# A change to a kernel

A Trainium2 kernel in raw Bass for eight cores. Each change is traced through the code before it is run; then its result is given, and at the end why.

## The inputs

From the reference program:

~~~python
D_MODEL = 2048
BATCH = 1
SEQ = 256
DEPTH = 1
CHUNK = 64
Q_BLOCK = 128
EPS = 1e-6
MLA_HEADS = 8
MLA_NOPE = 128
MLA_ROPE = 64
MLA_V = 128
MLA_Q_LORA = 512
MLA_KV_LORA = 512
ROPE_THETA = 10000.0
MLA_WIDTH = MLA_HEADS * MLA_V
POOL_WINDOWS = (2, 4, 8, 16)
POOL_GROUPS = 4
POOL_GROUP_W = 256
POOL_WIDTH = POOL_GROUPS * POOL_GROUP_W
GLA_HEADS = 4
GLA_DK = 128
GLA_DV = 256
GLA_GATE_RANK = 16
GLA_GATE_TAU = 16.0
GLA_QK_WIDTH = GLA_HEADS * GLA_DK
GLA_WIDTH = GLA_HEADS * GLA_DV
N_BRANCH = 3
BRANCH_WIDTH = 1024
SPLIT_SIZES = (MLA_Q_LORA, MLA_KV_LORA, MLA_ROPE, MLA_WIDTH,
               POOL_WIDTH, POOL_WIDTH,
               GLA_QK_WIDTH, GLA_QK_WIDTH, GLA_WIDTH,
               GLA_GATE_RANK, GLA_WIDTH,
               N_BRANCH * D_MODEL)
N_IN = sum(SPLIT_SIZES)
kernel_name = "hybrid_mla_pool_gla_gated_merge"
_drawn_inputs = setup_inputs
def setup_inputs(seed: int = 0) -> dict:
    key = jax.random.key(seed)
    ks = jax.random.split(key, 16)
    f32 = jnp.float32
    def nrm(k, shape, fan_in):
        return jax.random.normal(k, shape, f32) * (fan_in ** -0.5)
    def gain(k, shape):
        return 1.0 + 0.02 * jax.random.normal(k, shape, f32)
    return {
        "x": jax.random.normal(ks[0], (BATCH, SEQ, D_MODEL), f32),
        "positions": jnp.broadcast_to(jnp.arange(SEQ, dtype=jnp.int32)[None, :], (BATCH, SEQ)),
        "norm_g": gain(ks[1], (DEPTH, D_MODEL)),
        "w_in": nrm(ks[2], (DEPTH, D_MODEL, N_IN), D_MODEL),
        "b_merge": 0.02 * jax.random.normal(ks[3], (DEPTH, N_BRANCH, D_MODEL), f32),
        "mla_q_norm": gain(ks[4], (DEPTH, MLA_Q_LORA)),
        "mla_kv_norm": gain(ks[5], (DEPTH, MLA_KV_LORA)),
        "mla_w_uq": nrm(ks[6], (DEPTH, MLA_Q_LORA, MLA_HEADS * (MLA_NOPE + MLA_ROPE)), MLA_Q_LORA),
        "mla_w_ukv": nrm(ks[7], (DEPTH, MLA_KV_LORA, MLA_HEADS * (MLA_NOPE + MLA_V)), MLA_KV_LORA),
        "pool_w": nrm(ks[8], (DEPTH, POOL_GROUPS, POOL_GROUP_W, POOL_GROUP_W), POOL_GROUP_W),
        "pool_scale": gain(ks[9], (DEPTH, POOL_WIDTH)),
        "gla_w_gate": nrm(ks[10], (DEPTH, GLA_GATE_RANK, GLA_QK_WIDTH), GLA_GATE_RANK),
        "gla_b_gate": 0.02 * jax.random.normal(ks[11], (DEPTH, GLA_QK_WIDTH), f32),
        "gla_norm": gain(ks[12], (DEPTH, GLA_WIDTH)),
        "w_branch": nrm(ks[13], (DEPTH, N_BRANCH, BRANCH_WIDTH, D_MODEL), BRANCH_WIDTH),
        "w_out": nrm(ks[14], (DEPTH, D_MODEL, D_MODEL), D_MODEL),
        "final_norm": gain(ks[15], (D_MODEL,)),
    }
def setup_inputs(seed=0):
    import zlib
    import numpy as np
    out = dict(_drawn_inputs(seed))
    spreads = {}
    factors = {'norm_g': 3.685,
     'b_merge': 8.0,
     'mla_q_norm': 50.145,
     'mla_kv_norm': 48.646,
     'pool_scale': 95.559,
     'gla_b_gate': 41.222,
     'gla_norm': 200.0,
     'final_norm': 20.689}
    for name, (base, spread) in spreads.items():
        noise = np.random.default_rng([zlib.crc32(name.encode()), seed]).standard_normal(out[name].shape)
        drawn = base * np.exp(spread * noise) if base else spread * noise
        out[name] = __import__('jax').numpy.asarray(drawn.astype(out[name].dtype))
    for name, factor in factors.items():
        out[name] = (out[name] * factor).astype(out[name].dtype)
    return out
~~~

## The kernel

This version passes the check below. Parts that the changes do not touch are left out, as marked.

~~~python
from contextlib import ExitStack
import numpy as np
import concourse.bass as bass
from concourse import mybir
from concourse.alu_op_type import AluOpType as ALU
ACT = mybir.ActivationFunctionType
F32 = mybir.dt.float32
I32 = mybir.dt.int32
AX_X = mybir.AxisListType.X
CORES = 8
P = 128
D = 2048
SEQ = 256
TB = SEQ // P
OWN = SEQ // CORES
G4 = P // OWN
CHUNK = 64
EPS = 1e-6
HEADS, NOPE, ROPE, DV = 8, 128, 64, 128
HALF = ROPE // 2
QW = NOPE + ROPE
LORA = 512
G_HEADS, G_DK, G_DV, G_RANK, G_TAU = 4, 128, 256, 16, 16.0
WINDOWS = (2, 4, 8, 16)
GROUPS = 4
WIDTH = 1024
NEG = -1e30
KT = D // P
LT = LORA // P
NCOL = 512
SMALL = ROPE + G_RANK
C_Q, C_KV, C_KROPE, C_ZA = 0, LORA, 2 * LORA, 2 * LORA + ROPE
C_UB = C_ZA + WIDTH
C_ZB = C_UB + WIDTH
C_QC = C_ZB + WIDTH
C_VC = C_QC + 2 * LORA
C_LR = C_VC + WIDTH
C_ZC = C_LR + G_RANK
C_GATES = C_ZC + WIDTH
RING = 22528
LANDINGS = 16
PAIRED = ("branch0", "branch1", "branch2", "out")
W_COLS = C_VC - C_ZA
G_COLS = WIDTH + 3 * D
W_UB, W_ZB, W_Q, W_K = C_UB - C_ZA, C_ZB - C_ZA, C_QC - C_ZA, C_QC + LORA - C_ZA
G_GATES = WIDTH
SLOTS = {"lat": (4, 4, 2 * LORA), "w": (KT, 1, W_COLS), "g": (KT, 1, G_COLS), "vc": (8, 2, WIDTH), "uq": (4, 1, HEADS * QW),
         "uk": (1, HEADS, LORA), "uv": (2, 2, WIDTH), "pool": (1, 2 * GROUPS, 256), "out": (7, 2, D), "last": (2, 1, D)}
for _n in range(3):
    SLOTS[f"branch{_n}"] = (4, 2, D)
def _all(name):
    return [(name, k) for k in range(SLOTS[name][0])]
def _some(name, first, end):
    return [(name, k) for k in range(first, end)]
STREAM = (_all("lat") + _some("w", 0, 3) + _all("uq") + _some("w", 3, 5) + _all("uk") + _some("w", 5, KT) + _some("g", 0, 2) + _all("pool")
          + _some("g", 2, 3) + _all("uv") + _some("g", 3, KT) + [s for name in ("vc", "branch1", "branch0", "branch2", "out", "last") for s in _all(name)])
AT = {slot: n for n, slot in enumerate(STREAM)}
def ring_places():
    sizes = [SLOTS[name][1] * SLOTS[name][2] for name, _ in STREAM]
    places, room_after, head = [], [], 0
    for s, size in enumerate(sizes):
        if head + size > RING:
            head = 0
        older = [n for n in range(s) if places[n] < head + size and head < places[n] + sizes[n]]
        room_after.append(max(older[-1] + 1 if older else 0, s - LANDINGS + 1, 0))
        places.append(head)
        head += size
    return places, room_after
PLACE, ROOM_AFTER = ring_places()
K_ID, K_FREQ, K_CAUSAL = 0, P, P + HALF
K_BAND = K_CAUSAL + TB * OWN
K_END = K_BAND + P
R_BIAS, R_FNORM, R_POOL, R_GLA = 0, 3 * NCOL, 4 * NCOL, 4 * NCOL + 256
R_END = R_GLA + 256
M_RNE = 12582912.0
TWO_PI = 2 * np.pi
def _top(x, bits):
    m, e = np.frexp(x)
    return float(np.ldexp(np.round(np.ldexp(m, bits)), int(e) - bits))
# ... lines 80 to 82 left out
TURNS = []
# ... lines 84 to 87 left out
def token_order(core):
    return (np.arange(SEQ) + (core + 1) * OWN) % SEQ
def shape_constants(core):
    c = np.zeros((P, K_END), np.float32)
# ... lines 92 to 94 left out
    tok = token_order(core)
    own = tok[-OWN:]
    causal = (tok[:, None] <= own[None, :]).astype(np.float32)
    c[:, K_CAUSAL:K_CAUSAL + TB * OWN] = causal.reshape(TB, P, OWN).transpose(1, 0, 2).reshape(P, TB * OWN)
    near = tok[P:]
    for g, w in enumerate(WINDOWS):
        count = np.minimum(own + 1, w).astype(np.float32)
        inside = (near[:, None] <= own[None, :]) & (near[:, None] > own[None, :] - w)
        c[:, K_BAND + g * OWN:K_BAND + (g + 1) * OWN] = inside / count[None, :] - (near[:, None] == own[None, :])
    return c
def chunk_mask(core):
    tok = token_order(core)
    return np.where(tok // CHUNK <= tok[-1] // CHUNK, 0.0, NEG).astype(np.float32)[None]
def trunk_kernel(nc, x, positions, consts, mask, rows, spread, gains, gate_w, small_w, w_in, mla_w_uq, mla_w_ukT, mla_w_uv,
                 pool_w, w_branch, w_out, out):
    w_in_d = w_in.rearrange("(t p) n -> p t n", p=P)
    source = {
        "lat": w_in_d[:, :, 0:2 * LORA], "w": w_in_d[:, :, C_ZA:C_VC], "g": w_in_d[:, :, C_ZC:C_ZC + G_COLS], "vc": w_in_d[:, :, C_VC:C_VC + WIDTH],
        "uq": mla_w_uq.rearrange("(t p) n -> p t n", p=P),
        "uk": mla_w_ukT, "uv": mla_w_uv.rearrange("(t p) n -> p t n", p=P),
        "pool": pool_w.rearrange("g (t p) n -> p (g t) n", p=P), "out": w_out.rearrange("(k p t) n -> p k (t n)", p=P, t=2),
        "last": w_out[D - 2 * P:D, :].rearrange("(p t) n -> p t n", t=2),
    }
    for n in range(3):
        source[f"branch{n}"] = w_branch[n].rearrange("(k p t) n -> p k (t n)", p=P, t=2)
    with ExitStack() as ctx:
        def sb(name, shape, dt=F32):
            return ctx.enter_context(nc.sbuf_tensor(name, shape, dt))[tuple(slice(None) for _ in shape)]
        def sem(name):
            return ctx.enter_context(nc.semaphore(name))
# ... lines 125 to 132 left out
        glaT = h_all[:, 0:KT * P].rearrange("p (k t) -> p k t", k=KT)
# ... lines 134 to 136 left out
        q_lat, q_latT, mix_latT, soft = (head_mem[:, n * WIDTH:(n + 1) * WIDTH] for n in range(4))
# ... lines 138 to 140 left out
        mix_latT = mix_latT.rearrange("p (k q) -> p k q", k=LT)
# ... lines 142 to 152 left out
        N_ANG = 3 * HALF
# ... lines 154 to 170 left out
        za, zb, zc = sb("za", [P, 256]), sb("zb", [P, 256]), sb("zc", [P, 256])
        pooled, pooledT = sb("pooled", [P, 256]), sb("pooledT", [P, 2, P])
        lr_tok = pooled[:, 0:TB * G_RANK].rearrange("p (b r) -> p b r", b=TB)
        ya, yb, yc = sb("ya", [P, 256]), sb("yb", [P, 256]), sb("yc", [P, 256])
        yaT, ybT, ycT = sb("yaT", [P, 2, P]), sb("ybT", [P, 2, P]), sb("ycT", [P, 2, P])
# ... lines 176 to 191 left out
        peak, neg_peak, row_sum, row_inv = stat[:, 12:14], stat[:, 14:16], stat[:, 16:18], stat[:, 18:20]
# ... lines 193 to 196 left out
        bank = [ctx.enter_context(nc.psum_tensor(f"bank{k}", [P, NCOL], F32))[:, :] for k in range(8)]
        slot_landed = [sem(f"slot_landed{k}") for k in range(LANDINGS)]
        x_landed = [sem(f"x_landed{k}") for k in range(TB)]
        slot_used, const_landed, rows_landed = (sem("slot_used"), sem("const_landed"), sem("rows_landed"))
# ... lines 201 to 206 left out
        pool_mixed, poolT_done, za_done, zb_silu = (sem("pool_mixed"), sem("poolT_done"), sem("za_done"), sem("zb_silu"))
        zb_done, zc_silu, zc_done, angle_step = (sem("zb_done"), sem("zc_silu"), sem("zc_done"), sem("angle_step"))
# ... lines 209 to 219 left out
        lat_mixed, mix_latT_done, scores_ready = (sem("lat_mixed"), sem("mix_latT_done"), sem("scores_ready"))
        scores_done, peak_done, probs_done, inv_done = (sem("scores_done"), sem("peak_done"), sem("probs_done"), sem("inv_done"))
        probs_turned, probsT_done, ya_done = (sem("probs_turned"), sem("probsT_done"), sem("ya_done"))
        ya_turned, yaT_done, pooled_done = (sem("ya_turned"), sem("yaT_done"), sem("pooled_done"))
        pooled_turned, pooledT_done, yb_done = (sem("pooled_turned"), sem("pooledT_done"), sem("yb_done"))
        yb_turned, ybT_done, qc_done, k_dec_done = (sem("yb_turned"), sem("ybT_done"), sem("qc_done"), sem("k_dec_done"))
        qc_turned, q_dec_done, coef_ready, coef_done = (sem("qc_turned"), sem("q_dec_done"), sem("coef_ready"), sem("coef_done"))
        gla_mixed, glaT_done, o_ssq, o_ms, o_rstd = (sem("gla_mixed"), sem("glaT_done"), sem("o_ssq"), sem("o_ms"), sem("o_rstd"))
# ... lines 228 to 232 left out
        lr_turned = sem("lr_turned")
        def group(j):
            return slice(j * OWN, (j + 1) * OWN)
        MERGE_ORDER = (1, 0, 2)
        KR_BANKS = (3, 6)
        K_BANKS, QC_BANK = (3, 6), 7
        ZC_BANK, GATE_BANKS = 4, (5, 6, 7)
        LINEAR_BANK = 3
        VC_BANK, YC_BANK, OUT_BANK = 0, 4, 5
        BRANCH_BANK = (1, 2, 3)
        block = ctx.enter_context(nc.Block())
        @block.sync
        def _(sp):
# ... lines 246 to 248 left out
            for s, (name, k) in enumerate(STREAM):
                n, kts, cols = SLOTS[name]
                if ROOM_AFTER[s]:
                    sp.wait_ge(slot_used, ROOM_AFTER[s])
                dst, src = ring[:, PLACE[s]:PLACE[s] + kts * cols], source[name]
                if name in PAIRED:
# ... lines 255 to 261 left out
        def _(pe):
            mm = nc.tensor.matmul
            def slot(name, k):
                n, kts, cols = SLOTS[name]
                s = AT[name, k]
                pe.wait_ge(slot_landed[s % LANDINGS], 16 * (s // LANDINGS + 1))
                return ring[:, PLACE[s]:PLACE[s] + kts * cols].rearrange("p (t n) -> p t n", t=kts)
            def project_slot(name, k, dst, width, stationary, opened=False):
                n, kts, cols = SLOTS[name]
                w = slot(name, k)
                for t in range(kts):
                    kt = k * kts + t
                    for j in range(G4):
                        last = mm(dst[group(j), 0:width], stationary(kt, j), w[:, t, j * width:(j + 1) * width],
                                  start=kt == 0 and not opened, stop=kt == n * kts - 1)
                last.then_inc(slot_used, 1)
            def project(name, dst, width, stationary, opened=False):
                for k in range(SLOTS[name][0]):
                    project_slot(name, k, dst, width, stationary, opened)
            def own(kt, j):
                return h_own[:, kt, :]
# ... lines 283 to 299 left out
            def spread_rows(n):
                if n:
                    pe.wait_ge(rows_copied, n)
                mm(bank[7], spread_in, row_in[:, n * NCOL:(n + 1) * NCOL], start=True, stop=True).then_inc(rows_spread, 1)
# ... lines 304 to 307 left out
            for kt in range(KT):
# ... lines 309 to 318 left out
                if kt % 4 == 3:
                    last.then_inc(slot_used, 1)
                if kt < R_END // NCOL:
                    spread_rows(kt)
            def gates_and_pool(kt, w):
                first, end = kt == 0, kt == KT - 1
                w_z = w[:, 0:W_Q].rearrange("p (s n) -> p s n", s=3)
                for j in range(G4):
                    mm(bank[4][group(j), :].rearrange("p (s n) -> p s n", s=2), h_own[:, kt, :], w_z[:, 0:3:2, j * 256:(j + 1) * 256],
                       start=first, stop=end)
                for j in range(G4):
                    mm(bank[5][group(j), 0:256], poolT[:, kt, group(j)], w_z[:, 1, j * 256:(j + 1) * 256], start=first, stop=end)
            def linear_qk(kt, w):
                first, end = kt == 0, kt == KT - 1
                for h in range(G_HEADS):
                    mm(bank[QC_BANK][group(h), 0:G_DK], h_own[:, kt, :], w[:, W_Q + h * G_DK:W_Q + (h + 1) * G_DK], start=first, stop=end)
                for h in range(G_HEADS):
                    last = mm(bank[K_BANKS[h // 2]][:, h % 2 * SEQ:(h % 2 + 1) * SEQ], w[:, W_K + h * G_DK:W_K + (h + 1) * G_DK], hT[:, kt, :],
                              start=False, stop=end and h % 2 == 1)
                last.then_inc(slot_used, 1)
            def wide(first_kt, end_kt):
                for kt in range(first_kt, end_kt):
                    w = slot("w", kt)[:, 0]
                    gates_and_pool(kt, w)
                    linear_qk(kt, w)
            def turn(dst, src, ready, at, done):
                pe.wait_ge(ready, at)
                for n in range(2):
                    last = nc.tensor.transpose(dst[:, n * P:(n + 1) * P], src.rearrange("p (c t) -> p t c", t=2)[:, n], ident)
                last.then_inc(done, 1)
            def gates_and_zc(first_kt, end_kt):
                for kt in range(first_kt, end_kt):
                    first, end = kt == 0, kt == KT - 1
                    w = slot("g", kt)[:, 0]
                    for j in range(G4):
                        mm(bank[ZC_BANK][group(j), 0:256], h_own[:, kt, :], w[:, j * 256:(j + 1) * 256], start=first, stop=end)
                    for n in range(3):
                        for j in range(G4):
                            at = G_GATES + n * D + j * NCOL
                            last = mm(bank[GATE_BANKS[n]][group(j), :], h_own[:, kt, :], w[:, at:at + NCOL], start=first, stop=end)
                    last.then_inc(slot_used, 1)
            w = slot("w", 0)[:, 0]
            gates_and_pool(0, w)
# ... lines 362 to 393 left out
            pe.wait_ge(krT_done, 1)
            project("uq", bank[0], 2 * QW, lambda kt, j: cqT[:, kt, :])
            wide(3, 4)
            pe.wait_ge(lrT_done, 1)
# ... lines 398 to 404 left out
            pe.wait_ge(qT_done, 2)
            w = slot("uk", 0)
            for m in range(2):
                for j in range(G4):
                    last = mm(bank[m][group(j), :], qnT[:, m, group(j)], w[:, 2 * j + m, :], start=True, stop=True)
            last.then_inc(slot_used, 1)
            wide(5, 6)
            for m in range(2):
                pe.wait_ge((q_lat_low, q_lat_high)[m], 1)
                for kt in range(LT):
                    last = nc.tensor.transpose(bank[(2, 0)[m]][:, kt * P:(kt + 1) * P], q_lat[:, m, kt * P:(kt + 1) * P], ident)
                last.then_inc(q_lat_turned, 1)
            wide(6, KT)
            pe.wait_ge(q_latT_low, 1)
            pe.wait_ge(q_latT_high, 1)
            pe.wait_ge(mask_landed, 16)
            pe.wait_ge(ones_set, 1)
            for m in range(2):
                part = slice(m * SEQ, (m + 1) * SEQ)
                for kt in range(LT):
                    for j in range(G4):
                        mm(bank[1][group(j), part], q_latT[:, m, kt, group(j)], ckvT[:, kt, :], start=kt == 0, stop=False)
                for j in range(G4):
                    mm(bank[1][group(j), part], qrT[:, m, group(j)], krT, start=False, stop=False)
                for j in range(G4):
                    last = mm(bank[1][group(j), part], ones[0:1, 0:OWN], mask_row, start=False, stop=True)
            last.then_inc(scores_ready, 1)
            pe.wait_ge(za_done, 1)
            pe.wait_ge(zb_silu, 1)
            pe.wait_ge(pooled_done, 1)
            pe.wait_ge(k_copied, 2)
            pe.wait_ge(qc_done, 1)
            gates_and_zc(0, 1)
            for n in range(2):
                last = nc.tensor.transpose(bank[LINEAR_BANK][:, n * P:(n + 1) * P], pooled[:, n * P:(n + 1) * P], ident)
            last.then_inc(pooled_turned, 1)
            pe.wait_ge(probs_done, 2)
            for tb in range(TB):
                for m in range(2):
                    n = TB * tb + m
                    last = nc.tensor.transpose(bank[2][:, n * P:(n + 1) * P], probs[:, m, tb * P:(tb + 1) * P], ident)
            last.then_inc(probs_turned, 1)
            gates_and_zc(1, 2)
            pe.wait_ge(pooledT_done, 1)
            w = slot("pool", 0)
            for kt in range(2):
                for g in range(GROUPS):
                    last = mm(bank[LINEAR_BANK][group(g), 0:256], pooledT[:, kt, group(g)], w[:, 2 * g + kt, :], start=kt == 0, stop=kt == 1)
            last.then_inc(slot_used, 1)
            pe.wait_ge(probsT_done, 1)
            for n in range(2):
                for m in range(2):
                    kt = 2 * n + m
                    for tb in range(TB):
                        last = mm(bank[n][:, m * 2 * P:(m + 1) * 2 * P], c_tok[:, tb, kt * P:(kt + 1) * P],
                                  probsT[:, tb].rearrange("p m q -> p (m q)"), start=tb == 0, stop=tb == TB - 1)
                last.then_inc(lat_mixed, 1)
            gates_and_zc(2, 3)
            turn(bank[LINEAR_BANK], yb, yb_done, 1, yb_turned)
            pe.wait_ge(mix_latT_done, 2)
            w = [slot("uv", k) for k in range(2)]
            for m in range(2):
                for kt in range(LT):
                    for j in range(G4):
                        h = 2 * j + m
                        last = mm(bank[2][group(j), m * DV:(m + 1) * DV], mix_latT[:, kt, m * P + j * OWN:m * P + (j + 1) * OWN],
                                  w[kt // 2][:, kt % 2, h * DV:(h + 1) * DV], start=kt == 0, stop=kt == LT - 1)
            last.then_inc(slot_used, 2)
            gates_and_zc(3, 4)
            turn(bank[0], ya, ya_done, 2, ya_turned)
            pe.wait_ge(ybT_done, 1)
            pe.wait_ge(gate_w_landed, 16)
            def logits(h):
                mm(bank[LINEAR_BANK][:, h % 2 * SEQ:(h % 2 + 1) * SEQ], w_gate[:, h * G_DK:(h + 1) * G_DK], lrT,
                   start=True, stop=True).then_inc(logit_ready, 1)
            logits(0)
            logits(1)
            gates_and_zc(4, 5)
            pe.wait_ge(logit_done, 2)
            logits(2)
            logits(3)
            gates_and_zc(5, 7)
            pe.wait_ge(logit_done, G_HEADS)
            nc.tensor.transpose(bank[LINEAR_BANK][:, 0:P], qc_tok, ident).then_inc(qc_turned, 1)
            gates_and_zc(7, 8)
            pe.wait_ge(q_dec_done, 1)
            pe.wait_ge(k_dec_done, G_HEADS)
            for tb in range(TB):
                for h in range(G_HEADS):
                    last = mm(bank[LINEAR_BANK][:, tb * P + h * OWN:tb * P + (h + 1) * OWN], k_dec[:, h, tb * P:(tb + 1) * P], q_dec[:, h, :],
                              start=True, stop=True)
            last.then_inc(coef_ready, 1)
            gates_and_zc(8, 9)
            pe.wait_ge(coef_done, 1)
            for q in range(4):
                if q:
                    pe.wait_ge(glaT_done, q)
                for n in range(4):
                    kt = 4 * q + n
                    for tb in range(TB):
                        last = mm(bank[LINEAR_BANK][:, n * P:(n + 1) * P], x_tok[:, tb, kt * P:(kt + 1) * P], coefT[:, tb, :],
                                  start=tb == 0, stop=tb == TB - 1)
                last.then_inc(gla_mixed, 1)
                gates_and_zc(9 + q, 10 + q)
            gates_and_zc(13, KT)
            def branch(turn_no, yT, first_slot, end_slot):
                name = f"branch{MERGE_ORDER[turn_no]}"
                for k in range(first_slot, end_slot):
                    project_slot(name, k, bank[BRANCH_BANK[turn_no]], NCOL, lambda kt, j: yT[:, kt % 2, group(kt // 2)])
            pe.wait_ge(yaT_done, 1)
            pe.wait_ge(glaT_done, 4)
            project("vc", bank[VC_BANK], 256, lambda kt, j: glaT[:, kt, group(j)])
            branch(0, ybT, 0, 4)
            pe.wait_ge(zc_silu, 1)
            branch(1, yaT, 0, 2)
            turn(bank[YC_BANK], yc, yc_done, 1, yc_turned)
            branch(1, yaT, 2, 4)
            pe.wait_ge(ycT_done, 1)
            branch(2, ycT, 0, 4)
            pe.wait_ge(bias_added, 3)
            pe.wait_ge(merged_done, 3)
            for j in range(G4):
                rows_ = slice(P - OWN, P)
                mm(bank[OUT_BANK][group(j), :], ident[rows_, rows_], x_tok[rows_, TB - 1, j * NCOL:(j + 1) * NCOL], start=True, stop=False)
            for n in range(4):
                last = nc.tensor.transpose(bank[2 + n // 2][:, n % 2 * P:(n % 2 + 1) * P],
                                           merged.rearrange("p (h c t) -> p h t c", h=2, t=2)[:, n // 2, n % 2], ident)
# ... lines 532 to 535 left out
            for k in range(SLOTS["out"][0]):
                w = slot("out", k)
                for t in range(2):
                    kt = 2 * k + t
                    for j in range(G4):
                        last = mm(bank[OUT_BANK][group(j), :], mT[:, kt % 4, group(kt // 4)], w[:, t, j * NCOL:(j + 1) * NCOL], start=False, stop=False)
                last.then_inc(slot_used, 1)
            for t in range(2):
                w = slot("last", t)
                kt = KT - 2 + t
                for j in range(G4):
                    last = mm(bank[OUT_BANK][group(j), :], mT[:, kt % 4, group(kt // 4)], w[:, 0, j * NCOL:(j + 1) * NCOL], start=False, stop=t == 1)
                last.then_inc(slot_used, 1)
            pe.wait_ge(f_ssq, 1)
            mm(bank[0][:, 0:1], token_sum, ssq_f, start=True, stop=True).then_inc(f_summed, 1)
        def used(name):
            return AT[name, SLOTS[name][0] - 1] + 1
        @block.scalar
        def _(act):
# ... lines 555 to 567 left out
            act.wait_ge(gains_landed, 16)
            for a in range(0, KT // 2, 2):
                act.wait_ge(xT_ready, a + 1)
                for n in range(2):
                    kt = 2 * a + n
                    fn(hT[:, kt, :], bank[a % 3][:, n * SEQ:(n + 1) * SEQ], ACT.Copy, scale=g_norm[:, kt:kt + 1]).then_inc(hT_even, 1)
            for n in range(R_END // NCOL):
                act.wait_ge(rows_spread, n + 1)
                fn(row_all[:, n * NCOL:(n + 1) * NCOL], bank[7], ACT.Copy).then_inc(rows_copied, 1)
            act.wait_ge(angle_done, 2)
            fn(trig.rearrange("p c n -> p (c n)"), trig.rearrange("p c n -> p (c n)"), ACT.Sin).then_inc(trig_done, 1)
            act.wait_ge(slot_used, used("lat"))
            for tb in range(TB):
                if tb:
# ... lines 582 to 585 left out
            act.wait_ge(kr_turned, 1)
            fn(krT, bank[0][0:ROPE, 0:SEQ], ACT.Copy).then_inc(krT_done, 1)
            act.wait_ge(lr_turned, 1)
            fn(lrT, bank[2][0:G_RANK, 0:SEQ], ACT.Copy).then_inc(lrT_done, 1)
            act.wait_ge(slot_used, used("uq"))
            fn(q_tok.rearrange("p m n -> p (m n)"), bank[0][:, 0:2 * QW], ACT.Copy).then_inc(q_done, 1)
            act.wait_ge(q_turned, 1)
            fn(qnT.rearrange("p m t -> p (m t)"), bank[1][:, 0:2 * P], ACT.Copy).then_inc(qT_done, 1)
            fn(qrT.rearrange("p m t -> p (m t)"), bank[1][0:ROPE, 2 * P:4 * P], ACT.Copy).then_inc(qT_done, 1)
            act.wait_ge(slot_used, used("uk"))
            fn(q_lat[:, 0, :], bank[0], ACT.Copy).then_inc(q_lat_low, 1)
            act.wait_ge(q_lat_turned, 1)
            fn(q_latT[:, 0].rearrange("p k q -> p (k q)"), bank[2], ACT.Copy).then_inc(q_latT_low, 1)
            act.wait_ge(slot_used, used("w"))
            fn(za, bank[4][:, 0:256], ACT.Silu).then_inc(za_done, 1)
            fn(zb, bank[4][:, 256:512], ACT.Silu).then_inc(zb_silu, 1)
            fn(pooled, bank[5][:, 0:256], ACT.Copy).then_inc(pooled_done, 1)
            fn(qc_tok, bank[QC_BANK][:, 0:G_DK], ACT.Copy).then_inc(qc_done, 1)
            act.wait_ge(peak_done, 1)
            scale = float(QW) ** -0.5
            for m in range(2):
                fn(probs[:, m, :], bank[1][:, m * SEQ:(m + 1) * SEQ], ACT.Exp, bias=neg_peak[:, m:m + 1], scale=scale, accum_out=row_sum[:, m:m + 1]).then_inc(probs_done, 1)
            act.wait_ge(probs_turned, 1)
            fn(probsT.rearrange("p b m q -> p (b m q)"), bank[2], ACT.Copy).then_inc(probsT_done, 1)
            act.wait_ge(yb_turned, 1)
            fn(ybT.rearrange("p n t -> p (n t)"), bank[LINEAR_BANK][:, 0:256], ACT.Copy).then_inc(ybT_done, 1)
            act.wait_ge(ya_turned, 1)
            fn(yaT.rearrange("p n t -> p (n t)"), bank[0][:, 0:256], ACT.Copy).then_inc(yaT_done, 1)
            act.wait_ge(soft_arg, 1)
            fn(soft, soft, ACT.Exp).then_inc(soft_exp, 1)
            act.wait_ge(soft_exp, 1)
            fn(soft, soft, ACT.Ln, bias=1.0).then_inc(soft_log, 1)
            act.wait_ge(scanned, G_HEADS)
            act.wait_ge(b_end_done, 1)
            act.wait_ge(neg_b_done, 1)
            for h in range(G_HEADS):
                fn(k_decay[:, h, :], bcum[:, h, :], ACT.Exp, scale=-1.0 / G_TAU, bias=b_end[:, h:h + 1]).then_inc(k_decay_done, 1)
            for h in range(G_HEADS):
                fn(q_dec[:, h, :], bcum[:, h, SEQ - OWN:SEQ], ACT.Exp, scale=1.0 / G_TAU, bias=neg_b_end[:, h:h + 1]).then_inc(q_decay_done, 1)
            act.wait_ge(slot_used, used("g"))
            fn(zc, bank[ZC_BANK][:, 0:256], ACT.Silu).then_inc(zc_silu, 1)
            for n in range(3):
                act.wait_ge(bias_added, n + 1)
                fn(gates[n], gates[n], ACT.Tanh, scale=0.5).then_inc(gate_done, 1)
            act.wait_ge(slot_used, used("vc"))
            fn(junk[:, 0:G_DV], bank[VC_BANK][:, 0:G_DV], ACT.Square, accum_out=ssq_o).then_inc(o_ssq, 1)
            act.wait_ge(yc_turned, 1)
            fn(ycT.rearrange("p n t -> p (n t)"), bank[YC_BANK][:, 0:256], ACT.Copy).then_inc(ycT_done, 1)
            act.wait_ge(merged_turned, 1)
            fn(mergedT[:, 0:256], bank[2][:, 0:256], ACT.Copy, scale=0.5).then_inc(mergedT_done, 1)
            act.wait_ge(slot_used, used("last"))
            fn(junk, bank[OUT_BANK], ACT.Square, accum_out=ssq_f).then_inc(f_ssq, 1)
            act.wait_ge(f_gained, 1)
            act.wait_ge(f_rstd, 1)
            fn(y_out[:, 256:512], y_gained[:, 256:512], ACT.Copy, scale=rstd_f).then_inc(y_high_done, 1)
            act.wait_ge(y_high_done, 1)
            act.dma_start(out[:, 256:512], y_out[:, 256:512]).then_inc(stored, 16)
        @block.vector
        def _(dve):
            v = nc.vector
# ... lines 646 to 654 left out
            dve.wait_ge(gains_landed, 16)
            for a in range(1, KT // 2, 2):
                dve.wait_ge(xT_ready, a + 1)
                for n in range(2):
                    kt = 2 * a + n
                    v.tensor_scalar(hT[:, kt, :], bank[a % 3][:, n * SEQ:(n + 1) * SEQ], g_norm[:, kt:kt + 1], None, ALU.mult).then_inc(hT_odd, 1)
            dve.wait_ge(hT_even, KT // 2)
            dve.wait_ge(hT_odd, KT // 2)
            v.tensor_copy(h_own, hT[:, :, SEQ - OWN:SEQ]).then_inc(own_copied, 1)
            v.tensor_reduce(same_token, ident.rearrange("p (j t) -> p t j", j=G4), AX_X, ALU.add).then_inc(same_done, 1)
            dve.wait_ge(same_done, 1)
            v.tensor_copy(token_sum.rearrange("p (j t) -> p j t", j=G4), same_token.unsqueeze(1).broadcast_to([P, G4, OWN])).then_inc(token_sum_done, 1)
            def gained(dst, src, gains_):
                n = gains_.shape[1]
                return v.tensor_tensor(dst, src.rearrange("p (k t) -> p k t", k=n), gains_.unsqueeze(2).broadcast_to(list(dst.shape)), ALU.mult)
# ... lines 670 to 672 left out
            def rotate(src, cos, sin, dst, done, n):
                v.tensor_tensor(rope_a, src, cos, ALU.mult).then_inc(rope_part, 1)
                v.tensor_tensor(rope_b, src, sin, ALU.mult).then_inc(rope_part, 1)
                dve.wait_ge(rope_part, 2 * n + 2)
                v.tensor_tensor(dst[:, :, 0, :], rope_a[:, :, 0, :], rope_b[:, :, 1, :], ALU.subtract).then_inc(done, 1)
                v.tensor_tensor(dst[:, :, 1, :], rope_a[:, :, 1, :], rope_b[:, :, 0, :], ALU.add).then_inc(done, 1)
            dve.wait_ge(slot_used, used("lat"))
            for tb in range(TB):
                v.tensor_copy(kr_tok[:, tb, :], bank[KR_BANKS[tb]][:, 0:ROPE]).then_inc(kr_done, 1)
# ... lines 682 to 702 left out
            rotate(q_tok[:, :, NOPE:QW].rearrange("p m (s f) -> p m s f", s=2), own_trig[0], own_trig[1], q_rope, q_rope_done, 1)
            dve.wait_ge(slot_used, used("uk"))
            v.tensor_copy(q_lat[:, 1, :], bank[1]).then_inc(q_lat_high, 1)
            dve.wait_ge(q_lat_turned, 2)
            v.tensor_copy(q_latT[:, 1].rearrange("p k q -> p (k q)"), bank[0]).then_inc(q_latT_high, 1)
            dve.wait_ge(slot_used, used("w"))
            for n in range(2):
                v.tensor_copy(k_dec[:, 2 * n:2 * n + 2, :], bank[K_BANKS[n]].rearrange("p (h t) -> p h t", h=2)).then_inc(k_copied, 1)
            dve.wait_ge(scores_ready, 1)
            v.tensor_reduce(peak, bank[1].rearrange("p (m t) -> p m t", m=2), AX_X, ALU.max).then_inc(scores_done, 1)
            dve.wait_ge(scores_done, 1)
            v.tensor_scalar(neg_peak, peak, -(float(QW) ** -0.5), None, ALU.mult).then_inc(peak_done, 1)
            dve.wait_ge(pooled_turned, 1)
            v.tensor_copy(pooledT.rearrange("p n t -> p (n t)"), bank[LINEAR_BANK][:, 0:256]).then_inc(pooledT_done, 1)
            dve.wait_ge(probs_done, 2)
            v.reciprocal(row_inv, row_sum).then_inc(inv_done, 1)
            dve.wait_ge(zb_done, 1)
            dve.wait_ge(slot_used, used("pool"))
            v.tensor_tensor(yb, bank[LINEAR_BANK][:, 0:256], zb, ALU.mult).then_inc(yb_done, 1)
            for n in range(2):
                dve.wait_ge(lat_mixed, n + 1)
                gained(mix_latT[:, 2 * n:2 * n + 2, :], bank[n], g_kv[:, 2 * n:2 * n + 2]).then_inc(mix_latT_done, 1)
            dve.wait_ge(slot_used, used("uv"))
            dve.wait_ge(inv_done, 1)
            dve.wait_ge(za_done, 1)
            for m in range(2):
                part = slice(m * DV, (m + 1) * DV)
                v.scalar_tensor_tensor(out=ya[:, part], in0=bank[2][:, part], scalar=row_inv[:, m:m + 1], in1=za[:, part],
                                       op0=ALU.mult, op1=ALU.mult).then_inc(ya_done, 1)
            for h in range(G_HEADS):
                dve.wait_ge(logit_ready, h // 2 * 2 + 2)
                v.tensor_scalar(logit[:, h, :], bank[LINEAR_BANK][:, h % 2 * SEQ:(h % 2 + 1) * SEQ], b_gate[:, h:h + 1], None, ALU.add).then_inc(logit_done, 1)
            dve.wait_ge(logit_done, G_HEADS)
            all_logits = logit.rearrange("p h t -> p (h t)")
            v.scalar_tensor_tensor(out=soft, in0=all_logits, scalar=-1.0, in1=all_logits, op0=ALU.mult, op1=ALU.min).then_inc(soft_arg, 1)
            dve.wait_ge(soft_log, 1)
            v.scalar_tensor_tensor(out=all_logits, in0=all_logits, scalar=0.0, in1=soft, op0=ALU.min, op1=ALU.subtract).then_inc(log_a_done, 1)
            dve.wait_ge(log_a_done, 1)
            dve.wait_ge(ones_set, 1)
            for h in range(G_HEADS):
                v.tensor_tensor_scan(bcum[:, h, :], ones, logit[:, h, :], 0.0, ALU.mult, ALU.add).then_inc(scanned, 1)
            dve.wait_ge(scanned, G_HEADS)
            v.tensor_scalar(b_end, bcum[:, :, SEQ - OWN - 1], 1.0 / G_TAU, None, ALU.mult).then_inc(b_end_done, 1)
            v.tensor_scalar(neg_b_end, bcum[:, :, SEQ - OWN - 1], -1.0 / G_TAU, None, ALU.mult).then_inc(neg_b_done, 1)
            dve.wait_ge(k_copied, 2)
            dve.wait_ge(k_decay_done, G_HEADS)
            for h in range(G_HEADS):
                v.tensor_tensor(k_dec[:, h, :], k_dec[:, h, :], k_decay[:, h, :], ALU.mult).then_inc(k_dec_done, 1)
            dve.wait_ge(qc_turned, 1)
            dve.wait_ge(q_decay_done, G_HEADS)
            v.scalar_tensor_tensor(out=q_dec, in0=bank[LINEAR_BANK][:, 0:P].rearrange("p (h t) -> p h t", h=G_HEADS), scalar=float(G_DK) ** -0.5,
                                   in1=q_dec, op0=ALU.mult, op1=ALU.mult).then_inc(q_dec_done, 1)
            dve.wait_ge(coef_ready, 1)
            dve.wait_ge(causal_done, TB)
            v.tensor_tensor(coefT.rearrange("p b (h i) -> p b h i", h=G_HEADS), bank[LINEAR_BANK][:, 0:TB * P].rearrange("p (b h i) -> p b h i", b=TB, h=G_HEADS),
                            causal_norm.unsqueeze(2).broadcast_to([P, TB, G_HEADS, OWN]), ALU.mult).then_inc(coef_done, 1)
            for q in range(4):
                dve.wait_ge(gla_mixed, q + 1)
                gained(glaT[:, 4 * q:4 * q + 4, :], bank[LINEAR_BANK], g_norm[:, 4 * q:4 * q + 4]).then_inc(glaT_done, 1)
            dve.wait_ge(slot_used, used("g"))
            for n in range(3):
                v.tensor_tensor(gates[n], bank[GATE_BANKS[n]], row_all[:, R_BIAS + n * NCOL:R_BIAS + (n + 1) * NCOL], ALU.add).then_inc(bias_added, 1)
            def gate_branch(turn_no):
                n = MERGE_ORDER[turn_no]
                dve.wait_ge(gate_done, n + 1)
                dve.wait_ge(slot_used, used(f"branch{n}"))
                dst = gates[n] if turn_no else merged
                v.scalar_tensor_tensor(out=dst, in0=gates[n], scalar=1.0, in1=bank[BRANCH_BANK[turn_no]], op0=ALU.add, op1=ALU.mult).then_inc(gated, 1)
                if turn_no == 0:
                    dve.wait_ge(gated, 1)
                    dve.sem_inc(merged_done, 1)
                else:
                    dve.wait_ge(gated, turn_no + 1)
                    v.tensor_tensor(merged, merged, gates[n], ALU.add).then_inc(merged_done, 1)
            gate_branch(0)
            dve.wait_ge(slot_used, used("vc"))
            dve.wait_ge(o_rstd, 1)
            dve.wait_ge(zc_done, 1)
            v.scalar_tensor_tensor(out=yc, in0=bank[VC_BANK][:, 0:G_DV], scalar=rstd_o, in1=zc, op0=ALU.mult, op1=ALU.mult).then_inc(yc_done, 1)
            gate_branch(1)
            gate_branch(2)
# ... lines 784 to 792 left out
        @block.gpsimd
        def _(pool):
            g = nc.gpsimd
            g.memset(minus_half, -0.5).then_inc(pool_const, 1)
            pool.wait_ge(pool_const, 1)
            def inv_root(dst, ssq, of, ready, at, mid, at_mid, done):
                n = ssq.shape[1]
                pool.wait_ge(ready, at)
                g.tensor_scalar(ms_tmp[:, 0:n], ssq, 1.0 / of, EPS, ALU.mult, ALU.add).then_inc(mid, 1)
                pool.wait_ge(mid, at_mid)
                g.tensor_tensor(dst, ms_tmp[:, 0:n], minus_half[:, 0:n], ALU.pow).then_inc(done, 1)
            inv_root(rstd_x, ssq_x, D, x_ssq, 2, x_ms, 1, x_rstd)
            count = [0]
            def step(ins):
                count[0] += 1
                ins.then_inc(angle_step, 1)
                pool.wait_ge(angle_step, count[0])
            def ts(o, i0, s0, s1, op0, op1=None):
                if op1 is None:
                    step(g.tensor_scalar(o, i0, s0, None, op0))
                else:
                    step(g.tensor_scalar(o, i0, s0, s1, op0, op1))
            def tt(o, i0, i1, op):
                step(g.tensor_tensor(o, i0, i1, op))
            _, a, part, t, r, turns = ang
            pool.wait_ge(pos_landed, 16)
            pool.wait_ge(const_landed, 16)
            step(g.tensor_copy(pos_f[:, 0:3], pos))
            for n in range(3):
                ts(a[:, n * HALF:(n + 1) * HALF], freq, pos_f[:, n:n + 1], None, ALU.mult)
            step(g.memset(turns, 0.0))
            for scale, top, low in TURNS:
                ts(part, a, 1.0 / scale, M_RNE, ALU.mult, ALU.add)
                ts(part, part, M_RNE, None, ALU.subtract)
                ts(t, part, -scale, None, ALU.mult)
                tt(a, a, t, ALU.add)
                ts(t, part, top, None, ALU.mult)
                ts(r, t, M_RNE, None, ALU.add)
                ts(r, r, M_RNE, None, ALU.subtract)
                tt(t, t, r, ALU.subtract)
                tt(turns, turns, t, ALU.add)
                ts(t, part, low, None, ALU.mult)
                tt(turns, turns, t, ALU.add)
            def reduce(v):
                ts(part, v, 1.0 / TWO_PI, M_RNE, ALU.mult, ALU.add)
                ts(part, part, M_RNE, None, ALU.subtract)
                for p_i in (PI1, PI2, PI3):
                    ts(t, part, -p_i, None, ALU.mult)
                    tt(v, v, t, ALU.add)
# ... lines 842 to 854 left out
            inv_root(rstd_c, ssq_c, LORA, c_ssq, 2, c_ms, 1, c_rstd)
            pool.wait_ge(q_ms, 1)
            g.tensor_tensor(rstd_q, ms_q, minus_half[:, 0:1], ALU.pow).then_inc(q_rstd, 1)
            pool.wait_ge(zb_silu, 1)
            pool.wait_ge(rows_copied, 5)
            g.tensor_tensor(zb, zb, row_all[:, R_POOL:R_POOL + 256], ALU.mult).then_inc(zb_done, 1)
            pool.wait_ge(zc_silu, 1)
            g.tensor_tensor(zc, zc, row_all[:, R_GLA:R_GLA + 256], ALU.mult).then_inc(zc_done, 1)
            inv_root(rstd_o, ssq_o, G_DV, o_ssq, 1, o_ms, 1, o_rstd)
            pool.wait_ge(f_ms, 1)
            g.tensor_tensor(rstd_f, ms_f, minus_half[:, 0:1], ALU.pow).then_inc(f_rstd, 1)
def kernel(x, positions, norm_g, w_in, b_merge, mla_q_norm, mla_kv_norm, mla_w_uq, mla_w_ukv, pool_w, pool_scale,
# ... lines 867 to 869 left out
    def by_group(a):
        return np.asarray(a).reshape(G4, -1)
    def by_partition(a):
        return np.asarray(a).reshape(-1, P).T
# ... lines 874 to 894 left out
    for core in range(CORES):
        order = token_order(core)
        own = order[-OWN:]
        pos = np.concatenate([positions[order].reshape(TB, P), np.tile(positions[own], G4)[None]]).T
# ... lines 899 to 905 left out
    args = {n: nc.dram_tensor(f"{n}_dram", a.shape, mybir.dt.from_np(a.dtype), kind="ExternalInput").ap() for n, a in maps[0].items()}
    out = nc.dram_tensor("out_dram", (P, NCOL), F32, kind="ExternalOutput").ap()
# ... lines 908 to 912 left out
~~~

## The check

Each version is built for the chip and then run in the instruction-level simulator with its race detector on. The run must end, and the outputs must be finite and agree with the reference within bounds. A version can fail by a data race, a semaphore race, a deadlock, NaN or inf, wrong values, a read of memory that it has not written, or a refusal by the build. The simulator fills memory that was never written with NaN and refuses most reads of bytes that still belong to an earlier tile. The race detector takes semaphore waits and drains, with what follows from them, as order. Queue order serves between TensorE's matmuls and transposes, except in the row-tile case below; on another engine it does not order a compute instruction's write after an earlier compute instruction's read, whatever the distance. It also counts as data races, when nothing orders them, two engines on one PSUM bank and 32-partition quadrant, reads included; two matmuls from different row tiles of one tiling mode into one bank and quadrant; and two Pool instructions in which different Q7 cores both read or both write the same 16 partitions, the cores being counted from each operand's start partition. A wait on an engine's compute instruction covers its earlier compute instructions. Most reads of SBUF or PSUM bytes last written under another tensor's name are refused, padding included.

## Change 1, to the kernel above

~~~diff
--- before.py
+++ after.py
@@ -52,8 +52,8 @@
     return [(name, k) for k in range(SLOTS[name][0])]
 def _some(name, first, end):
     return [(name, k) for k in range(first, end)]
-STREAM = (_all("lat") + _some("w", 0, 3) + _all("uq") + _some("w", 3, 5) + _all("uk") + _some("w", 5, KT) + _some("g", 0, 2) + _all("pool")
-          + _some("g", 2, 3) + _all("uv") + _some("g", 3, KT) + [s for name in ("vc", "branch1", "branch0", "branch2", "out", "last") for s in _all(name)])
+STREAM = (_all("lat") + _some("w", 0, 3) + _all("uq") + _some("w", 3, 5) + _all("uk") + _some("w", 5, KT)
+          + [s for name in ("g", "pool", "uv", "vc", "branch1", "branch0", "branch2", "out", "last") for s in _all(name)])
 AT = {slot: n for n, slot in enumerate(STREAM)}
 def ring_places():
     sizes = [SLOTS[name][1] * SLOTS[name][2] for name, _ in STREAM]
@@ -445,12 +445,6 @@
                     last = nc.tensor.transpose(bank[2][:, n * P:(n + 1) * P], probs[:, m, tb * P:(tb + 1) * P], ident)
             last.then_inc(probs_turned, 1)
             gates_and_zc(1, 2)
-            pe.wait_ge(pooledT_done, 1)
-            w = slot("pool", 0)
-            for kt in range(2):
-                for g in range(GROUPS):
-                    last = mm(bank[LINEAR_BANK][group(g), 0:256], pooledT[:, kt, group(g)], w[:, 2 * g + kt, :], start=kt == 0, stop=kt == 1)
-            last.then_inc(slot_used, 1)
             pe.wait_ge(probsT_done, 1)
             for n in range(2):
                 for m in range(2):
@@ -459,20 +453,8 @@
                         last = mm(bank[n][:, m * 2 * P:(m + 1) * 2 * P], c_tok[:, tb, kt * P:(kt + 1) * P],
                                   probsT[:, tb].rearrange("p m q -> p (m q)"), start=tb == 0, stop=tb == TB - 1)
                 last.then_inc(lat_mixed, 1)
-            gates_and_zc(2, 3)
-            turn(bank[LINEAR_BANK], yb, yb_done, 1, yb_turned)
-            pe.wait_ge(mix_latT_done, 2)
-            w = [slot("uv", k) for k in range(2)]
-            for m in range(2):
-                for kt in range(LT):
-                    for j in range(G4):
-                        h = 2 * j + m
-                        last = mm(bank[2][group(j), m * DV:(m + 1) * DV], mix_latT[:, kt, m * P + j * OWN:m * P + (j + 1) * OWN],
-                                  w[kt // 2][:, kt % 2, h * DV:(h + 1) * DV], start=kt == 0, stop=kt == LT - 1)
-            last.then_inc(slot_used, 2)
-            gates_and_zc(3, 4)
-            turn(bank[0], ya, ya_done, 2, ya_turned)
-            pe.wait_ge(ybT_done, 1)
+            gates_and_zc(2, 4)
+            pe.wait_ge(pooledT_done, 1)
             pe.wait_ge(gate_w_landed, 16)
             def logits(h):
                 mm(bank[LINEAR_BANK][:, h % 2 * SEQ:(h % 2 + 1) * SEQ], w_gate[:, h * G_DK:(h + 1) * G_DK], lrT,
@@ -511,9 +493,30 @@
                 name = f"branch{MERGE_ORDER[turn_no]}"
                 for k in range(first_slot, end_slot):
                     project_slot(name, k, bank[BRANCH_BANK[turn_no]], NCOL, lambda kt, j: yT[:, kt % 2, group(kt // 2)])
+            pe.wait_ge(glaT_done, 4)
+            w = slot("pool", 0)
+            for kt in range(2):
+                for g in range(GROUPS):
+                    last = mm(bank[LINEAR_BANK][group(g), 0:256], pooledT[:, kt, group(g)], w[:, 2 * g + kt, :], start=kt == 0, stop=kt == 1)
+            last.then_inc(slot_used, 1)
+            pe.wait_ge(mix_latT_done, 2)
+            w = [slot("uv", k) for k in range(2)]
+            for m in range(2):
+                for kt in range(LT):
+                    for j in range(G4):
+                        h = 2 * j + m
+                        last = mm(bank[2][group(j), m * DV:(m + 1) * DV], mix_latT[:, kt, m * P + j * OWN:m * P + (j + 1) * OWN],
+                                  w[kt // 2][:, kt % 2, h * DV:(h + 1) * DV], start=kt == 0, stop=kt == LT - 1)
+            last.then_inc(slot_used, 2)
+            def vc_slots(first, end):
+                for k in range(first, end):
+                    project_slot("vc", k, bank[VC_BANK], 256, lambda kt, j: glaT[:, kt, group(j)])
+            vc_slots(0, 4)
+            turn(bank[LINEAR_BANK], yb, yb_done, 1, yb_turned)
+            turn(bank[1], ya, ya_done, 2, ya_turned)
+            vc_slots(4, 8)
+            pe.wait_ge(ybT_done, 1)
             pe.wait_ge(yaT_done, 1)
-            pe.wait_ge(glaT_done, 4)
-            project("vc", bank[VC_BANK], 256, lambda kt, j: glaT[:, kt, group(j)])
             branch(0, ybT, 0, 4)
             pe.wait_ge(zc_silu, 1)
             branch(1, yaT, 0, 2)
@@ -607,10 +610,6 @@
                 fn(probs[:, m, :], bank[1][:, m * SEQ:(m + 1) * SEQ], ACT.Exp, bias=neg_peak[:, m:m + 1], scale=scale, accum_out=row_sum[:, m:m + 1]).then_inc(probs_done, 1)
             act.wait_ge(probs_turned, 1)
             fn(probsT.rearrange("p b m q -> p (b m q)"), bank[2], ACT.Copy).then_inc(probsT_done, 1)
-            act.wait_ge(yb_turned, 1)
-            fn(ybT.rearrange("p n t -> p (n t)"), bank[LINEAR_BANK][:, 0:256], ACT.Copy).then_inc(ybT_done, 1)
-            act.wait_ge(ya_turned, 1)
-            fn(yaT.rearrange("p n t -> p (n t)"), bank[0][:, 0:256], ACT.Copy).then_inc(yaT_done, 1)
             act.wait_ge(soft_arg, 1)
             fn(soft, soft, ACT.Exp).then_inc(soft_exp, 1)
             act.wait_ge(soft_exp, 1)
@@ -627,6 +626,10 @@
             for n in range(3):
                 act.wait_ge(bias_added, n + 1)
                 fn(gates[n], gates[n], ACT.Tanh, scale=0.5).then_inc(gate_done, 1)
+            act.wait_ge(yb_turned, 1)
+            fn(ybT.rearrange("p n t -> p (n t)"), bank[LINEAR_BANK][:, 0:256], ACT.Copy).then_inc(ybT_done, 1)
+            act.wait_ge(ya_turned, 1)
+            fn(yaT.rearrange("p n t -> p (n t)"), bank[1][:, 0:256], ACT.Copy).then_inc(yaT_done, 1)
             act.wait_ge(slot_used, used("vc"))
             fn(junk[:, 0:G_DV], bank[VC_BANK][:, 0:G_DV], ACT.Square, accum_out=ssq_o).then_inc(o_ssq, 1)
             act.wait_ge(yc_turned, 1)
@@ -716,19 +719,9 @@
             v.tensor_copy(pooledT.rearrange("p n t -> p (n t)"), bank[LINEAR_BANK][:, 0:256]).then_inc(pooledT_done, 1)
             dve.wait_ge(probs_done, 2)
             v.reciprocal(row_inv, row_sum).then_inc(inv_done, 1)
-            dve.wait_ge(zb_done, 1)
-            dve.wait_ge(slot_used, used("pool"))
-            v.tensor_tensor(yb, bank[LINEAR_BANK][:, 0:256], zb, ALU.mult).then_inc(yb_done, 1)
             for n in range(2):
                 dve.wait_ge(lat_mixed, n + 1)
                 gained(mix_latT[:, 2 * n:2 * n + 2, :], bank[n], g_kv[:, 2 * n:2 * n + 2]).then_inc(mix_latT_done, 1)
-            dve.wait_ge(slot_used, used("uv"))
-            dve.wait_ge(inv_done, 1)
-            dve.wait_ge(za_done, 1)
-            for m in range(2):
-                part = slice(m * DV, (m + 1) * DV)
-                v.scalar_tensor_tensor(out=ya[:, part], in0=bank[2][:, part], scalar=row_inv[:, m:m + 1], in1=za[:, part],
-                                       op0=ALU.mult, op1=ALU.mult).then_inc(ya_done, 1)
             for h in range(G_HEADS):
                 dve.wait_ge(logit_ready, h // 2 * 2 + 2)
                 v.tensor_scalar(logit[:, h, :], bank[LINEAR_BANK][:, h % 2 * SEQ:(h % 2 + 1) * SEQ], b_gate[:, h:h + 1], None, ALU.add).then_inc(logit_done, 1)
@@ -762,6 +755,16 @@
             dve.wait_ge(slot_used, used("g"))
             for n in range(3):
                 v.tensor_tensor(gates[n], bank[GATE_BANKS[n]], row_all[:, R_BIAS + n * NCOL:R_BIAS + (n + 1) * NCOL], ALU.add).then_inc(bias_added, 1)
+            dve.wait_ge(zb_done, 1)
+            dve.wait_ge(slot_used, used("pool"))
+            v.tensor_tensor(yb, bank[LINEAR_BANK][:, 0:256], zb, ALU.mult).then_inc(yb_done, 1)
+            dve.wait_ge(slot_used, used("uv"))
+            dve.wait_ge(inv_done, 1)
+            dve.wait_ge(za_done, 1)
+            for m in range(2):
+                part = slice(m * DV, (m + 1) * DV)
+                v.scalar_tensor_tensor(out=ya[:, part], in0=bank[2][:, part], scalar=row_inv[:, m:m + 1], in1=za[:, part],
+                                       op0=ALU.mult, op1=ALU.mult).then_inc(ya_done, 1)
             def gate_branch(turn_no):
                 n = MERGE_ORDER[turn_no]
                 dve.wait_ge(gate_done, n + 1)
~~~

### Trace

**Step 1. Hunks.**
- `STREAM`: all 16 `g` slots now come before `pool` and `uv`, which changes `AT`, `PLACE` and `ROOM_AFTER`.
- PE, first removal: the pool matmuls (bank 3) leave the place after `gates_and_zc(1, 2)`.
- PE, second removal: the yb turn (bank 3), the uv matmuls (bank 2), the ya turn (bank 0) and `wait_ge(ybT_done, 1)` leave. `gates_and_zc(2, 4)` and `wait_ge(pooledT_done, 1)` take their place.
- PE, addition: after the `g` slots come pool, uv, `vc_slots(0, 4)`, yb to bank 3, ya to bank 1, `vc_slots(4, 8)`, then the waits on ybT and yaT.
- ACT: the ybT and yaT copies move behind the three Tanh instructions, and yaT now reads bank 1.
- DVE: the yb and ya products move behind the three bias adds.

**Step 2. Does the ring still agree with the PE's consumption order?** Indices: lat 0-3, w0-2 4-6, uq 7-10, w3-4 11-12, uk 13, w5-15 14-24, g 25-40, pool 41, uv 42-43, vc 44-51, branch1 52-55. The PE consumes `g` up to 15, then pool, uv 0 and 1, vc 0 to 7, then branch1 (`MERGE_ORDER[0]` is 1). That is stream order, so each count on `slot_used` names the intended slots: used g = 41, pool = 42, uv = 44, vc = 52.

**Step 3. Places by hand.** Sizes: w 4096, g 7168, pool 2048, uv 2048, vc 2048, branch 4096. First trips: lat at 0, 4096, 8192, 12288, w0 at 16384, and w1 wraps to 0. Middle: w14 at 0, w15 at 4096, g0 at 8192, g1 at 15360 ending exactly at 22528, g2 at 0, g3 at 7168, g4 at 14336. The cycle repeats: g13 at 14336, g14 at 0, g15 at 7168. Then pool is at 14336, uv0 at 16384, uv1 at 18432, vc0 at 20480 and vc1 at 0.

pool, uv0, uv1 and vc0 all overlap g13 (index 38), so they need 39. vc1 needs 40, and vc4 at 6144 touches g15 and needs 41. branch1 slot 0 at 14336 covers pool and uv0 and needs 43. Slot 1 at 18432 covers uv1 and vc0 and needs 45.

**Step 4. Can opening two uv slots at once lock?** `w = [slot("uv", k) for k in range(2)]` waits for both before any uv increment. By then `slot_used` is 42, and uv1 asks for 39 (the landing bound is 43 - 15 = 28). Both DMAs may issue. branch1 slot 0 asks for 43, which the later `then_inc(slot_used, 2)` takes to 44. No cycle here.

**Step 5. Bank 3 in time.** The pooled transposes write it, DVE copies to `pooledT`, and the PE waits `pooledT_done` before `logits(0)`. So the removed `ybT_done` wait has a substitute for the bank's new previous reader. logits(2), qc, coef and the gla mixes keep their waits.

The pool matmuls follow `pe.wait_ge(glaT_done, 4)`, which covers the last `gained` read of bank 3. DVE reads pool's result after `used("pool")`, and the yb turn waits `yb_done`. ACT reads after `yb_turned`. `branch(2, ycT, 0, 4)` writes bank 3 after `ybT_done`. Each handover has a wait.

**Step 6. Bank 2.** ACT's probsT copy reads it, and `probsT_done` is waited before the latent mix. The uv matmuls come later. DVE reads after `used("uv")`, and the ya turn waits `ya_done` 2. branch(1) writes bank 2 later in PE order. Closed by `turn(bank[1], ya, ya_done, 2, ya_turned)`.

**Step 7. Bank 0, with an accumulation split in two.** DVE's last read is `gained(mix_latT..., bank[0])`, covered by `mix_latT_done` 2 before uv. Then vc writes columns 0:256 per quadrant. `vc_slots(0, 4)` runs kt 0 to 7 with start only at kt 0, and `vc_slots(4, 8)` runs kt 8 to 15 with stop at 15. Would a turn in between clear written bits? The turns target banks 3 and 1, and the Trainium skill's PSUM page confines the clearing to the output's own bank. Had ya stayed in bank 0, the sum would have been broken; it has moved.

**Step 8. Bank 1.** It held lat mix n=1, read under `mix_latT_done` 2. The ya transpose comes after, and ACT copies `bank[1][:, 0:256]`. branch(0) writes bank 1 only after `pe.wait_ge(yaT_done, 1)`. Closed there. All these outputs use 128-row contractions, so no new row-tile pair appears. The 16-row logits follow the pooled transposes, but the `pooledT_done` wait stands between.

**Step 9. Is there a cycle between engines?** DVE: two mix_latT trips, logits, scan, q_dec, coef, glaT, bias adds at 41, then yb at 42, ya at 44. The PE reaches 41 without needing yb or ya. It reaches 44 needing only glaT and mix_latT. The yb turn needs `zb_done`, a Pool product after `zb_silu` and `rows_copied` 5, both early.

ACT: zc Silu at 41, and the Tanhs need `bias_added` 1 to 3, which DVE gives before yb. ACT then waits `yb_turned` and `ya_turned`, both issued before vc slot 4. `used("vc")` comes next, and the PE's `ybT_done` wait is met. No engine waits backwards.

**Step 10. Longer lives.** pooledT has its own `sb`, as do za, zb, ya, yb and their transposes. `lr_tok` aliases `pooled`, not `pooledT`, and is early. `row_inv` is `stat[:, 18:20]`, waited by `inv_done`.

mix_latT is the exposed one. It is now read after `soft`, `logit`, `bcum`, `k_decay` and the gates are written. The printed split `head_mem[:, n * WIDTH:(n + 1) * WIDTH]` puts mix_latT at 2048:3072 and soft at 3072:4096, hence disjoint. glaT lies in `h_all`, another name. The definitions of logit, bcum, k_decay and gates are left out, so whether one reuses mix_latT's bytes is not settled by printed lines.

**Step 11. Do removed waits expose another buffer?** ACT no longer waits `ya_turned` before the soft Exp, but it waits `soft_arg`, which follows `logit_ready`, a PE increment later than the latent mix. DVE writes logits after the same `logit_ready`. Reads of probsT and c_tok by the PE therefore precede those writes.

**Step 12. Semaphores and legality.** Every increment of `slot_used` still comes from the PE in stream order. The yb and ya counts are unchanged. Each moved DVE product has only one PSUM tensor input, with zb or za in SBUF.

**Step 13. Weighing.** No printed line yields a fault. The riskiest new access is the ya transpose into bank 1 amid the vc accumulation, closed by `mix_latT_done` before it and `yaT_done` after it. The remaining doubt is the late read of mix_latT against buffers whose places are left out. The forecast is that the version passes.

Verdict before the run: it passes the check (chance of passing: 71 in 100).

### Result

The version passed the check. It also gave the right result on a Trainium2 chip.

## Why change 1 passed

A near version failed with a data race:

~~~text
PsumBankConflict: PSUM bank conflict (core 0): PE WRITE(bank3) and the earlier DVE READ(bank3) both use PSUM bank 3, partitions 0-31, and nothing orders them: the earlier instruction is DVE instruction #73 and engine PE is only synchronized with DVE instructions through #72.
Prior Instruction I-1713 : DVE TensorTensor wait:S[gla_mixed]>=4 out=[dt.float32@h_all_set+1536:[[4096, 128], [1, 512]]] in=[dt.float32@bank3_set:[[512, 128], [1, 512]], dt.float32@gain_set+12:[[28, 128], [1, 4], [0, 128]]] op=AluOpType.mult  update:S[glaT_done]++1
[cut]
~~~

From that version to this one:

~~~diff
--- before.py
+++ after.py
@@ -494,5 +494,5 @@
                 for k in range(first_slot, end_slot):
                     project_slot(name, k, bank[BRANCH_BANK[turn_no]], NCOL, lambda kt, j: yT[:, kt % 2, group(kt // 2)])
-            pe.wait_ge(pooledT_done, 1)
+            pe.wait_ge(glaT_done, 4)
             w = slot("pool", 0)
             for kt in range(2):
@@ -512,5 +512,4 @@
                 for k in range(first, end):
                     project_slot("vc", k, bank[VC_BANK], 256, lambda kt, j: glaT[:, kt, group(j)])
-            pe.wait_ge(glaT_done, 4)
             vc_slots(0, 4)
             turn(bank[LINEAR_BANK], yb, yb_done, 1, yb_turned)
~~~

The weak place is bank 3, where the pool matmuls now follow the last GLA mix. With `q` = 3, the PE fills the bank after waiting only for `glaT_done` 3. DVE then reads it in the fourth `gained(glaT[...], bank[LINEAR_BANK], ...)`, which raises `glaT_done` to 4. `pe.wait_ge(glaT_done, 4)` before `slot("pool", 0)` holds the next write until that read completes.

The near version had `pe.wait_ge(pooledT_done, 1)` there and took `glaT_done` 4 only before `vc_slots(0, 4)`, after the pool matmuls. Its message names the pair: a PE write to bank 3 against DVE #73, the read that waits `gla_mixed` 4, with the PE synchronized only through #72. `pooledT_done` is an earlier DVE event and cannot cover #73. Moving the wait removes the conflict.

The deciding rule is in the message and the PSUM page: two engines on one bank and quadrant need an order, reads included. Before this change, `project("vc", ...)` followed the same count, and the PE's next bank 3 write was `branch(2, ...)`. The near version was not run on a chip as far as shown. The page measures PE-write against VectorE-read collisions as real errors, so an actual overlap would do harm.

The trace in hindsight. Step 5 decided it: it puts the pool matmuls behind `glaT_done` 4 and ties that to the last `gained` read of bank 3. Step 13 ranks the ya transpose as riskiest, while the near version broke on the bank 3 handover.

Step 10 is false in part: mix_latT is "now read after" the gates "are written". The uv matmuls wait for `mix_latT_done` 2 and follow `glaT_done` 4, and nothing makes them wait for `bias_added`, so the gate writes may come before or after.

Step 10 also rested on left-out definitions. The pass settles that doubt for the simulator, and the right result on the chip agrees with it. The recount of ring places, slot indices and thresholds (39, 40, 41, 43, 45) holds.

To carry over. When PE work that reuses a PSUM bank is moved behind another user of that bank, check that the PE first waits for the last read by that new predecessor, here the fourth `glaT_done`, and not merely for its own operand.
